# First-tile schedule: routing-key store and load order, the mix plan of the first two tiles, and the order of the gate exponential and the next tile's projection copies

A Trainium2 kernel in raw Bass, reviewed for correctness before it was run.

## The reference

~~~python
import math
import jax
import jax.numpy as jnp
from jax import lax
import numpy as np
D_MODEL = 1024
BATCH = 1
SEQ = 512
DEPTH = 2
MIX_WIDTH = D_MODEL
GDN_HEADS = 4
GDN_DK = D_MODEL // 8
GDN_DV = D_MODEL // 8
GDN_CONV = 4
GDN_CHUNK = 64
GDN_QK = GDN_HEADS * GDN_DK
GDN_V = GDN_HEADS * GDN_DV
SC_WIDTH = D_MODEL // 4
SC_CONV = 3
DIFF_HEADS = 4
DIFF_DV = D_MODEL // 16
DIFF_DQK = DIFF_DV // 2
DIFF_QK = DIFF_HEADS * 2 * DIFF_DQK
DIFF_V = DIFF_HEADS * DIFF_DV
ATTN_BLOCK = 128
REL_BUCKETS = 32
REL_MAX_DIST = 128
PEER_HEADS = 8
PEER_KEYS = 128
PEER_EXPERTS = PEER_KEYS * PEER_KEYS
PEER_TOPK = 16
PEER_DKEY = D_MODEL // 4
PEER_BLOCK = 128
EPS = 1e-6
IN_SPLITS = (GDN_QK, GDN_QK, GDN_V, GDN_V, GDN_HEADS, GDN_HEADS,
             SC_WIDTH, SC_WIDTH, SC_WIDTH,
             DIFF_QK, DIFF_QK, DIFF_V)
IN_WIDTH = 2 * GDN_QK + 2 * GDN_V + 2 * GDN_HEADS + 3 * SC_WIDTH + 2 * DIFF_QK + DIFF_V
kernel_name = 'hybrid_gdn_shortconv_diffattn_peer'
def rms_norm(x, gain):
    xf = x.astype(jnp.float32)
    y = xf * lax.rsqrt(jnp.mean(xf * xf, axis=-1, keepdims=True) + EPS)
    return (y * gain.astype(jnp.float32)).astype(x.dtype)
def l2_norm(x):
    xf = x.astype(jnp.float32)
    return (xf * lax.rsqrt(jnp.sum(xf * xf, axis=-1, keepdims=True) + EPS)).astype(x.dtype)
def causal_depthwise_conv(x, w):
    width, ch = w.shape
    return lax.conv_general_dilated(
        x, w[:, None, :].astype(x.dtype), window_strides=(1,), padding=[(width - 1, 0)],
        dimension_numbers=('NWC', 'WIO', 'NWC'), feature_group_count=ch)
def gated_delta_rule(q, k, v, g, beta):
    b, s, h, dk = q.shape
    dv = v.shape[-1]
    nc = s // GDN_CHUNK
    f32 = jnp.float32
    def chunks(t):
        t = t.reshape((b, nc, GDN_CHUNK, h) + t.shape[3:])
        return jnp.moveaxis(t, (1, 3), (0, 2))
    qc = chunks(q.astype(f32) * (dk ** -0.5))
    kc = chunks(k.astype(f32))
    vc = chunks(v.astype(f32))
    gc = jnp.cumsum(chunks(g.astype(f32)), axis=-1)
    bc = chunks(beta.astype(f32))
    idx = jnp.arange(GDN_CHUNK)
    tril = idx[:, None] >= idx[None, :]
    strict = idx[:, None] > idx[None, :]
    decay = jnp.exp(jnp.where(tril, gc[..., :, None] - gc[..., None, :], -jnp.inf))
    kb = kc * bc[..., None]
    vb = vc * bc[..., None]
    lower = jnp.where(strict, jnp.einsum('nbhid,nbhjd->nbhij', kb, kc) * decay, 0.0)
    eye = jnp.eye(GDN_CHUNK, dtype=f32)
    tmat = lax.linalg.triangular_solve(eye + lower, jnp.broadcast_to(eye, lower.shape),
                                       left_side=True, lower=True, unit_diagonal=True)
    u = jnp.einsum('nbhij,nbhjd->nbhid', tmat, vb)
    w = jnp.einsum('nbhij,nbhjd->nbhid', tmat, kb * jnp.exp(gc)[..., None])
    qk_intra = jnp.where(tril, jnp.einsum('nbhid,nbhjd->nbhij', qc, kc) * decay, 0.0)
    def step(state, inp):
        q_i, k_i, u_i, w_i, g_i, a_i = inp
        v_new = u_i - jnp.einsum('bhcd,bhde->bhce', w_i, state)
        o = (jnp.einsum('bhcd,bhde->bhce', q_i * jnp.exp(g_i)[..., None], state)
             + jnp.einsum('bhij,bhje->bhie', a_i, v_new))
        g_last = g_i[..., -1]
        state = (state * jnp.exp(g_last)[..., None, None]
                 + jnp.einsum('bhcd,bhce->bhde', k_i * jnp.exp(g_last[..., None] - g_i)[..., None], v_new))
        return state, o
    state0 = jnp.zeros((b, h, dk, dv), f32)
    _, o = lax.scan(step, state0, (qc, kc, u, w, gc, qk_intra))
    return jnp.moveaxis(o, (0, 2), (1, 3)).reshape(b, s, h, dv)
def gdn_mixer(q, k, v, z, b_logit, a_logit, conv_w, a_log, dt_bias, out_norm):
    bsz, s, _ = q.shape
    dt = q.dtype
    qkv = jax.nn.silu(causal_depthwise_conv(jnp.concatenate([q, k, v], axis=-1), conv_w))
    q, k, v = jnp.split(qkv, [GDN_QK, 2 * GDN_QK], axis=-1)
    q = l2_norm(q.reshape(bsz, s, GDN_HEADS, GDN_DK))
    k = l2_norm(k.reshape(bsz, s, GDN_HEADS, GDN_DK))
    v = v.reshape(bsz, s, GDN_HEADS, GDN_DV)
    beta = jax.nn.sigmoid(b_logit.astype(jnp.float32))
    g = -jnp.exp(a_log.astype(jnp.float32)) * jax.nn.softplus(a_logit.astype(jnp.float32) + dt_bias.astype(jnp.float32))
    o = gated_delta_rule(q, k, v, g, beta)
    o = rms_norm(o, out_norm) * jax.nn.silu(z.reshape(bsz, s, GDN_HEADS, GDN_DV).astype(jnp.float32))
    return o.reshape(bsz, s, GDN_V).astype(dt)
def short_conv_mixer(gate_b, gate_c, hx, conv_w):
    return gate_b * causal_depthwise_conv(gate_c * hx, conv_w)
def rel_bucket(rel):
    max_exact = REL_BUCKETS // 2
    n = jnp.maximum(rel, 0)
    large = max_exact + (jnp.log(jnp.maximum(n, max_exact).astype(jnp.float32) / max_exact)
                         / math.log(REL_MAX_DIST / max_exact) * (REL_BUCKETS - max_exact)).astype(jnp.int32)
    large = jnp.minimum(large, REL_BUCKETS - 1)
    return jnp.where(n < max_exact, n, large)
def diff_attention(q, k, v, q_gain, k_gain, lam_params, subln, rel_bias, lambda_init):
    bsz, s, _ = q.shape
    f32 = jnp.float32
    q = rms_norm(q.reshape(bsz, s, DIFF_HEADS, 2, DIFF_DQK), q_gain) * (DIFF_DQK ** -0.5)
    k = rms_norm(k.reshape(bsz, s, DIFF_HEADS, 2, DIFF_DQK), k_gain)
    v = v.reshape(bsz, s, DIFF_HEADS, DIFF_DV)
    lp = lam_params.astype(f32)
    lam = jnp.exp(jnp.sum(lp[0] * lp[1])) - jnp.exp(jnp.sum(lp[2] * lp[3])) + lambda_init
    nqb = s // ATTN_BLOCK
    qb = q.reshape(bsz, nqb, ATTN_BLOCK, DIFF_HEADS, 2, DIFF_DQK).transpose(1, 0, 3, 4, 2, 5)
    kt = k.transpose(0, 2, 3, 1, 4)
    vt = v.transpose(0, 2, 1, 3)
    k_pos = jnp.arange(s)
    def block(args):
        q_blk, i = args
        q_pos = i * ATTN_BLOCK + jnp.arange(ATTN_BLOCK)
        rel = q_pos[:, None] - k_pos[None, :]
        bias = jnp.moveaxis(rel_bias[rel_bucket(rel)], -1, 0).astype(f32)
        logits = jnp.einsum('bhmqd,bhmkd->bhmqk', q_blk, kt).astype(f32) + bias[None, :, None]
        logits = jnp.where(rel >= 0, logits, -jnp.inf)
        p = jax.nn.softmax(logits, axis=-1)
        attn = p[:, :, 0] - lam * p[:, :, 1]
        return jnp.einsum('bhqk,bhkd->bhqd', attn.astype(vt.dtype), vt)
    o = lax.map(block, (qb, jnp.arange(nqb)))
    o = o.transpose(1, 0, 3, 2, 4).reshape(bsz, s, DIFF_HEADS, DIFF_DV)
    o = rms_norm(o, subln) * (1.0 - lambda_init)
    return o.reshape(bsz, s, DIFF_V)
def peer_ffn(x, w_q, sub_keys, u_tab, v_tab):
    bsz, s, d = x.shape
    t = bsz * s
    xf = x.reshape(t, d)
    q = (xf @ w_q).reshape(t, PEER_HEADS, 2, PEER_DKEY // 2)
    scores = jnp.einsum('thpd,hpnd->thpn', q, sub_keys).astype(jnp.float32)
    s_top, i_top = lax.top_k(scores, PEER_TOPK)
    cand = (s_top[:, :, 0, :, None] + s_top[:, :, 1, None, :]).reshape(t, PEER_HEADS, PEER_TOPK * PEER_TOPK)
    cand_idx = (i_top[:, :, 0, :, None] * PEER_KEYS + i_top[:, :, 1, None, :]).reshape(t, PEER_HEADS, PEER_TOPK * PEER_TOPK)
    best, pos = lax.top_k(cand, PEER_TOPK)
    expert_idx = jnp.take_along_axis(cand_idx, pos, axis=-1)
    gates = jax.nn.softmax(best, axis=-1)
    nb = t // PEER_BLOCK
    def block(args):
        x_blk, idx_blk, g_blk = args
        hid = jax.nn.gelu(jnp.einsum('td,thkd->thk', x_blk, u_tab[idx_blk]), approximate=False)
        coef = (g_blk * hid.astype(jnp.float32)).astype(x_blk.dtype)
        return jnp.einsum('thk,thkd->td', coef, v_tab[idx_blk])
    out = lax.map(block, (xf.reshape(nb, PEER_BLOCK, d),
                          expert_idx.reshape(nb, PEER_BLOCK, PEER_HEADS, PEER_TOPK),
                          gates.reshape(nb, PEER_BLOCK, PEER_HEADS, PEER_TOPK)))
    return out.reshape(bsz, s, d)
def setup_inputs(seed: int = 0) -> dict:
    key = jax.random.key(seed)
    ks = jax.random.split(key, 20)
    f32 = jnp.float32
    def nrm(k, shape, scale):
        return jax.random.normal(k, shape, f32) * scale
    dt = jnp.exp(jax.random.uniform(ks[6], (DEPTH, GDN_HEADS), f32, math.log(1e-3), math.log(1e-1)))
    return {
        'x': nrm(ks[0], (BATCH, SEQ, D_MODEL), 1.0),
        'rel_bias': nrm(ks[1], (REL_BUCKETS, DIFF_HEADS), 0.5),
        'attn_norm': 1.0 + nrm(ks[2], (DEPTH, D_MODEL), 0.02),
        'w_in': nrm(ks[3], (DEPTH, D_MODEL, IN_WIDTH), D_MODEL ** -0.5),
        'gdn_conv': nrm(ks[4], (DEPTH, GDN_CONV, 2 * GDN_QK + GDN_V), GDN_CONV ** -0.5),
        'gdn_a_log': jnp.log(jax.random.uniform(ks[5], (DEPTH, GDN_HEADS), f32, 1.0, 16.0)),
        'gdn_dt_bias': dt + jnp.log(-jnp.expm1(-dt)),
        'gdn_out_norm': 1.0 + nrm(ks[7], (DEPTH, GDN_DV), 0.02),
        'sc_conv': nrm(ks[8], (DEPTH, SC_CONV, SC_WIDTH), SC_CONV ** -0.5),
        'diff_q_norm': 1.0 + nrm(ks[9], (DEPTH, DIFF_DQK), 0.02),
        'diff_k_norm': 1.0 + nrm(ks[10], (DEPTH, DIFF_DQK), 0.02),
        'diff_lambda': nrm(ks[11], (DEPTH, 4, DIFF_DQK), 0.1),
        'diff_subln': 1.0 + nrm(ks[12], (DEPTH, DIFF_DV), 0.02),
        'w_out': nrm(ks[13], (DEPTH, MIX_WIDTH, D_MODEL), MIX_WIDTH ** -0.5),
        'ffn_norm': 1.0 + nrm(ks[14], (DEPTH, D_MODEL), 0.02),
        'peer_wq': nrm(ks[15], (DEPTH, D_MODEL, PEER_HEADS * PEER_DKEY), D_MODEL ** -0.5),
        'peer_keys': nrm(ks[16], (DEPTH, PEER_HEADS, 2, PEER_KEYS, PEER_DKEY // 2), (PEER_DKEY // 2) ** -0.5),
        'peer_u': nrm(ks[17], (DEPTH, PEER_EXPERTS, D_MODEL), D_MODEL ** -0.5),
        'peer_v': nrm(ks[18], (DEPTH, PEER_EXPERTS, D_MODEL), 0.25),
    }
def reference(x, rel_bias, attn_norm, w_in, gdn_conv, gdn_a_log, gdn_dt_bias, gdn_out_norm,
              sc_conv, diff_q_norm, diff_k_norm, diff_lambda, diff_subln, w_out, ffn_norm,
              peer_wq, peer_keys, peer_u, peer_v):
    offsets = np.cumsum(IN_SPLITS)[:-1].tolist()
    h = x
    for l in range(DEPTH):
        lambda_init = 0.8 - 0.6 * math.exp(-0.3 * l)
        n = rms_norm(h, attn_norm[l])
        proj = n @ w_in[l]
        gq, gk, gv, gz, gb, ga, sb, sc, sh, dq, dk, dv = jnp.split(proj, offsets, axis=-1)
        y_gdn = gdn_mixer(gq, gk, gv, gz, gb, ga, gdn_conv[l], gdn_a_log[l], gdn_dt_bias[l], gdn_out_norm[l])
        y_sc = short_conv_mixer(sb, sc, sh, sc_conv[l])
        y_diff = diff_attention(dq, dk, dv, diff_q_norm[l], diff_k_norm[l], diff_lambda[l],
                                diff_subln[l], rel_bias, lambda_init)
        mixed = jnp.concatenate([y_gdn.astype(h.dtype), y_sc.astype(h.dtype), y_diff.astype(h.dtype)], axis=-1)
        h = h + mixed @ w_out[l]
        h = h + peer_ffn(rms_norm(h, ffn_norm[l]), peer_wq[l], peer_keys[l], peer_u[l], peer_v[l])
    return h
_drawn_inputs = setup_inputs
def setup_inputs(seed=0):
    import zlib
    import numpy as np
    out = dict(_drawn_inputs(seed))
    spreads = {}
    factors = {'gdn_out_norm': 3.085, 'diff_q_norm': 3.234, 'diff_k_norm': 3.213, 'diff_subln': 3.407}
    for name, (base, spread) in spreads.items():
        noise = np.random.default_rng([zlib.crc32(name.encode()), seed]).standard_normal(out[name].shape)
        drawn = base * np.exp(spread * noise) if base else spread * noise
        out[name] = jnp.asarray(drawn.astype(out[name].dtype))
    for name, factor in factors.items():
        out[name] = (out[name] * factor).astype(out[name].dtype)
    return out
~~~

## The kernel before

This version passed the check below.

Parts that the change does not touch are left out, as marked.

~~~python
import math
from contextlib import ExitStack
import concourse.bass as bass
import numpy as np
from concourse import mybir
P = 128
D = 1024
SEQ = 512
DEPTH = 2
TILES = SEQ // P
PAIRS = DEPTH * TILES
KC = D // P
EPS = 1e-6
GH = 4
TAPS = 4
SC_TAPS = 3
IN_W = 3592
C_Z, C_B, C_A, C_SC, C_DQ, C_DV = 1536, 2048, 2052, 2056, 2824, 3336
BLK = IN_W // 8
BUCKETS = 32
MASK_ROW = BUCKETS
ROWS_OH = 64
MASKED = -1e30
GW = 1024
STRIP = 512
STRIP_IN = 640
EXPERTS = 16384
TOPK = 16
PH = 8
K = PH * TOPK
UNIT = 4
HALF = K // 2
NV = HALF // UNIT
SLOTS = 15
HELD = (('wq', 0, 0), ('wq', 0, 2), ('wq', 0, 4), ('wq', 0, 6), ('wq', 1, 0), ('wq', 1, 2), ('wq', 1, 4), ('wq', 1, 6))
LEVELS = 7
WSLOTS = 4
PG, PA, P_CW, P_SW, P_ON, P_QG, P_SUB, P_NA, P_DT, P_LAM = 0, 1024, 1032, 1080, 1086, 1214, 1278, 1342, 1346, 1350
P_W = 1351
MODE = ("solo", "follow") + ("lead", "follow") * 3
FRONT = {0: (0,), 2: (2, 3), 4: (4, 5), 6: (6, 7)}
BACK = {0: (1,)}
TAILS = {t: (t,) for t in range(PAIRS)}
# ... lines 44 to 47 left out
WIDE = 2
PIECES = 8
PIECE = KC // PIECES * WIDE * 512
OUT_ORDER = (4, 5, 0, 1, 2, 3, 6, 7)
# ... lines 52 to 62 left out
def order_of_banks(t):
# ... lines 64 to 66 left out
    out += [f"{n}.{t}" for n in ("gcum", "grow") if t == 0]
    out += [f"xT{i}.{t}" for i in range(3)]
    out += banks_of("pj", 2, front) + banks_of("pj", 3, front)
    out += [f"{n}.{t}" for n in
            ([] if t == 0 else ["sT0", "sT1", "gcum", "grow"])
            + ["cN0", "cN1", "cN2", "qhT", "khT", "kbT", "kk", "qk"] + (["sT0", "sT1"] if t == 0 else []) + ([] if opens(t) else ["qgT"]) + ["X0"]
            + [f"{n}{m}" for m in range(1, LEVELS - 1) for n in ("X", "D", "DT")] + ["dT", "X6", "DT6"]
            + ([] if opens(t) else ["wT"]) + ["vn", "oo", "sn", "lg00", "lg01", "yT", "lg10", "lg11"]
            + [n for h in range(2) for n in (f"aT{h}", f"lg{h+2}0", f"lg{h+2}1", f"pv{h}")] + ["aT2", "pv2", "aT3", "pv3", "zT"]]
    tails = TAILS[t]
    out += banks_of("op", 0, tails) if t else []
    out += [f"mT{i}.{k}" for k in tails for i in range(2)]
    for part in score_parts(t):
        out += [f"wq{i}.{k}" for g in groups_of(part) for k in tails for i in part if i in blocks_of(g)]
        out += [f"{n}{i}.{k}" for k in tails for n in ("qT", "sc") for i in part]
    out += [f"nT{i}.{k}" for k in back_of(t) for i in range(2)]
    out += [n for g in range(4) for n in banks_of("pj", g, back_of(t))]
# ... lines 84 to 93 left out
BANKS = 4
WEIGHTS = [(t, kind, g, who) for t in range(PAIRS) for kind, g, who in weights_of(t)]
FIRST_ITEM = {(kind, g, k): PIECES * i for i, (t, kind, g, who) in enumerate(WEIGHTS) for k in who}
PRODUCT = {banks_of(kind, g, who)[-1]: PIECES * i + PIECES for i, (t, kind, g, who) in enumerate(WEIGHTS)}
HELD_AT = {}
# ... lines 99 to 102 left out
EARLY = 5 * PIECES
# ... lines 104 to 118 left out
LOADS, ARRIVES = buffers()
ALL_BANKS = [n for t in range(PAIRS) for n in order_of_banks(t)]
BANK = {n: (i % BANKS, i // BANKS + 1) for i, n in enumerate(ALL_BANKS)}
FIRST_OUT = banks_of("op", 0, TAILS[0])
BANK.update({"ba.0": (BANKS + 1, 1), FIRST_OUT[0]: (BANKS, 1), FIRST_OUT[1]: (BANKS + 1, 2)})
FULL = {}
_seen = [0] * (BANKS + len(FIRST_OUT))
for _n in ALL_BANKS + ["ba.0"] + FIRST_OUT:
    _seen[BANK[_n][0]] += _n not in PRODUCT
    FULL[_n] = _seen[BANK[_n][0]]
TIMES = {"mx_ready": LEVELS, "eg_ready": 3, "gate_arg": 2, "g_ready": 2, "lg_ready": 8, "exp_ready": 8, "attn_ready": 4,
         "gates_arg": 2, "gates_exp": 2, "gelu_ready": 2, "gated": 2, "coef_ready": 2, "idx_ready": 2, "idxR_ready": 2}
def nth(name, k, i=1):
    return TIMES.get(name, 1) * k + i
SELECT = ""
PLAN = {
    0: 'sc:N r9:U r10:UUUUUUUUUUUUUUUUUUUUUUUUUUUUUUUUUUUUUU r11:RUU r12:UU r13:UU r14:UU r15:UU r16:UUU r17:UUU r18:UUU r19:UUU r20:UUU r21:G',
    1: 'n0:C n1:VV pj3:V xT:UU pj4:UU pj5:VUUU pj6:VUU pj7:V conv:UUV cN:UUV kbT:UUUUV X0:UV L1:UUV L2:UUV L3:UV L4:UV L5:UU L6:RUUU wT:UUV vn:UUU sn:V y:U pv3:UUUU op0:U op1:UUUUUU wq0:UUUUUUUUUUUU wq1:UUU wq2:UUU sc:G r2:C r3:V r6:V r9:V r12:V r14:V r15:NU r18:V r20:R',
    2: 'n0:UU n1:UUUUUUUUUUUUUU pj0:UUU pj1:UUVU pj2:UUUUUU pj3:UUUUVUUUUUUUUUUU xT:UUUUUUU pj5:UUUUUUUU pj6:UUUUU pj7:UUUUUU cN:UUVUV kbT:GVU X0:UV L1:UUV L2:UUUU L3:UV L4:UUV L5:UV L6:CUUUUS wT:UUV vn:UUUU sn:V y:VU at1:V at2:UV at3:V pv3:UUU op0:UUU op1:VUUURUUU nm:V wq0:UUUUUUUU wq1:UUUUUU wq2:UU wq3:UUU r2:N r3:V r4:VV r5:VVG r9:C r10:V r11:V r13:V r14:V r15:UUU r16:V r17:V r18:V r20:U turn:U',
    3: 'n0:UUVU pj3:UU xT:URV pj4:V pj6:U pj7:UU conv:VUU cN:UUV kbT:UUUUVUUUUU X0:UV L1:UVUUUUU L2:VUUUUUUU L3:U L4:UUUUUUUU L5:UUVUUUUU L6:UUUV wT:UVUUUUUUUU vn:SUGU sn:C y:UUUVV at1:V at2:UVVR at3:UUUU pv3:UUUVUU op0:UUU op1:UUUUUU wq0:UUUUUUU wq1:UU wq2:UUUUUUUU wq3:UUUUUUUUUUUUU sc:UUUUU r0:V r2:VVV r6:V r7:V r9:VVV r11:GV r13:C r15:V r17:V r19:VV r20:N turn:U',
    4: 'n0:UU n1:UUUUUUU pj0:UUUUUUUUUUUU pj1:UUUUUUUUUUU pj2:UUUUUUUUUUUUUUU pj3:UUU xT:UUU pj4:UUUUUUU pj5:UUUUUUUUU pj6:UUUUUUU pj7:GVUU conv:VU cN:VU kbT:VV X0:URV L1:UUU L2:V L3:V L4:V L5:VU L6:VUU wT:UCUUUVUUS vn:VUUUUU sn:UU y:UUVV at1:UV at2:V at3:UU pv3:U op0:UU op1:VV wq0:UUUUUUU wq1:U wq2:UU wq3:UUUU sc:URUUUU r1:V r3:NV r4:G r5:V r6:V r7:VVC r9:VV r12:VV r14:U r17:UUV r18:VUU r19:UUU r20:V r21:V turn:U',
    5: 'n0:V n1:U pj0:UUUUU pj2:UUUUU pj3:UUU xT:UV pj4:UUU pj5:U pj6:VUU pj7:U conv:RU cN:UUUVV kbT:VUUUU X0:UUUUV L1:UUU L2:VUUUU L3:UUVU L4:UUU L5:UU L6:UUUUVUV wT:GUUS vn:CUUUU sn:UV y:UUUUVUUV pv3:UUUUUUU op0:UUUUUUUUUUU op1:UUUVVU wq0:UUUUUUUUUUUUUUUUUU wq1:UUU wq2:UUUUU wq3:UUU sc:U r4:VV r6:V r9:VV r10:VV r12:GV r13:R r14:CV r16:V r17:V r18:VN r19:V r21:V turn:U',
    6: 'n0:V n1:UUUUUUUUUUU pj0:UUUUU pj1:RVU pj2:UUUUUUUU pj3:UUUUUU xT:UUUUUUUUU pj4:UUUU pj5:UUU pj6:UUUUUU pj7:UUUUUUUU cN:VUV kbT:V X0:VUV L1:GUU L2:UVUUU L3:UV L4:V L5:VUU L6:CUVU wT:VUUSU vn:UVUU sn:V y:UV at1:V at2:UV at3:U pv3:UUUUUUU op0:UUUU op1:UUUUUU wq0:UUU wq1:UUUUUUUUU wq2:UUUUU wq3:UUUUUUUUU sc:VU r2:VV r3:VV r5:R r6:V r9:GVV r10:V r12:V r13:N r14:U r15:C r16:VUVV r19:U turn:U',
    7: 'n0:UUU n1:VU pj1:U pj2:UV pj3:UUUUUUUU pj4:VU pj5:UUU pj6:UU pj7:VUUU conv:VUUUUU cN:UUV kbT:UUUVUU X0:R L1:UUUUUUUUV L2:VUUU L3:V L4:UUUV L5:UVVUUUUUU L6:UUU wT:UUUU vn:GUUUU sn:CV y:SUUUV at1:VVV at2:UVV at3:U pv3:UUUV op0:UUUU op1:UUUUUUVUU nm:UU wq0:UUUU wq1:UUUUUUUUU wq2:UUUUUUUUU wq3:UVU sc:UUV r0:V r1:UVUU r2:UVUV r4:VURU r5:G r6:VUUCV r8:VVN r9:VV r10:VUVUUUUU r11:UU r12:UUUUUURU r13:UUUUV r14:UUVUU r15:UUUUVU r16:UUVUUU r17:UUVUUUUUU r18:UU r19:VUUVUUUUUU r20:UUV r21:UUUUUUUUUUUU turn:UUUUUU',
    8: 'end:UUUUUUUGUVUCVUUSUVUUVUUUUUVURUVVUVVVUUVUVUUUUUVVUUUUVUUUUUUUUUUUUUUUVUUUUGUUUUCVVVVVVVVVVVSVVVVVV',
}
def schedule():
    out, row = {}, 0
    per_tile = {"U": K, "V": 2 * NV, "R": 2, "G": 2, "C": 2, "S": 1, "N": 1}
    n = dict.fromkeys(per_tile, 0)
    for t in range(PAIRS + 1):
        out[t] = []
        for part in PLAN[t].split():
# ... lines 152 to 158 left out
ORDER = schedule()
ROWS = [(kind, k, n) for t in ORDER for _, kind, k, n, _ in ORDER[t] for _ in range({"U": 1, "V": UNIT}.get(kind, 0))]
OUTPUT_AT = {"lg0": (0, 1, 2, 3), "y": (4, 5), "pv0": (6,), "pv1": (7,), "pv3": (8, 9, 10, 11)}
STRIPS_AT = {"kbT": 0, "X0": 1, "D1": 2, "D2": 3}
STRIPS_BACK = {"X0": 0, "L1": 1, "L2": 2, "L3": 3}
KEYS_AT = {"L4": (0,), "D4": (1,), "D5": (2,), "D6": (3,), "wT": (4,), "nm": (5, 6, 7)}
KEYS_BACK = {"L6": (0, 1), "wT": (2,), "vn": (3,), "y": (4,), "mT": (5, 6, 7)}
QUARTER = P // UNIT
WBUFS = 4
AHEAD = 2
def build(nc, x, rel_bias, attn_norm, w_in, gdn_conv, gdn_a_log, gdn_dt_bias, gdn_out_norm, sc_conv, diff_q_norm,
          diff_k_norm, diff_lambda, diff_subln, w_out, ffn_norm, peer_wq, peer_keys, peer_u, peer_v,
          bucket_onehot, out, strip_scr, keys_scr, par_scr, proj_scr):
    f32, i32, u32 = mybir.dt.float32, mybir.dt.int32, mybir.dt.uint32
    ALU = mybir.AluOpType
    ACT = mybir.ActivationFunctionType
    AX = mybir.AxisListType.X
    ctx = ExitStack()
    with ctx:
        def sb(name, cols, dt=f32):
            return ctx.enter_context(nc.sbuf_tensor(name, [P, cols], dt))
        def sem(name):
            return ctx.enter_context(nc.semaphore(name))
# ... lines 182 to 184 left out
        par1, lam2, taps, sctaps, keys_in = ring[:, 0:P_W], ring[:, 2368:2624], ring[:, 2688:4224], ring[:, 4224:4480], ring[:, 4480:8576]
        bucket_of, bias_of, bias_wide, sketch, keys_out = ring[:, 8576:9600], ring[:, 9600:9604], ring[:, 9664:10176], ring[:, 10240:10896], ring[:, 11008:15104]
        sT_first, xs_first, gates_w, gates_in = ring[:, 1408:2176], ring[:, 2176:2436], ring[:, 15104:15168], ring[:, 15168:15176]
        gbc_first, ya_first, yb_first = ring[:, 2688:3200], ring[:, 3200:3456], ring[:, 3456:3712]
# ... lines 189 to 208 left out
        work = [ctx.enter_context(nc.psum_tensor(f"work{b}", [P, 512], f32)) for b in range(BANKS)]
        accs = ctx.enter_context(nc.psum_tensor("accs", [P, D], f32))
        n2U = ctx.enter_context(nc.psum_tensor("n2U", [P, D], f32))
# ... lines 212 to 214 left out
        S = {n: sem(n) for n in (
# ... lines 216 to 220 left out
            "dve_chain", "par_loaded", "keys_loaded", "gates_arg", "gates_exp", "gelu_ready", "gated", "coef_ready")}
        full = [sem(f"bank_full{b}") for b in range(BANKS + len(FIRST_OUT))]
        free = [sem(f"bank_free{b}") for b in range(BANKS + len(FIRST_OUT))]
        row_in = [sem(f"row{r}") for r in range(SLOTS)]
        idx_first = sem("idx_first")
        usedU, usedV, idx_ready, idxR_ready, blocks_ready = sem("usedU"), sem("usedV"), sem("idx_ready"), sem("idxR_ready"), sem("blocks_ready")
        wrow = [sem(f"weights{i}") for i in range(WSLOTS)]
        held_in = [sem(f"held{i}") for i in range(len(HELD))]
        w_used = sem("w_used")
        act_end, pe_end, step_go, dve_drained, drained_tick = sem("act_end"), sem("pe_end"), sem("step_go"), sem("dve_drained"), sem("pool_tick")
        out_done, out_ready = sem("out_done"), sem("out_ready")
        pro_load, pro_bias, pro_misc, pro_pool, pro_dve, pro_pe, pro_scr, pro_done = (sem(n) for n in (
            "pro_load", "pro_bias", "pro_misc", "pro_pool", "pro_dve", "pro_pe", "pro_scr", "pro_done"))
        pro_key, pro_keyT, pro_act, pro_exp, pro_lam = (sem(n) for n in ("pro_key", "pro_keyT", "pro_act", "pro_exp", "pro_lam"))
        pro_strip, pro_gain, pro_taps, pro_rest = sem("pro_strip"), sem("pro_gain"), sem("pro_taps"), sem("pro_rest")
        pro_gates = sem("pro_gates")
        pro_chain, met, pro_ffn = sem("pro_chain"), sem("steps_met"), sem("pro_ffn")
        def v3(ap, b, c):
            return ap.rearrange("p (b c) -> p b c", b=b, c=c)
        def rep(ap, axis, n):
            s = list(ap.shape)
            return ap.unsqueeze(axis).to_broadcast(s[:axis] + [n] + s[axis:])
        def layer(j):
            return j // TILES
        def cut(ap, size, i):
            return ap[:, i * size:(i + 1) * size]
        conv_x, conv_y, sT, xs = ar[:, 0:1572], ar[:, 1572:3108], ar[:, 3108:3876], ar[:, 0:260]
        sq, kb, qhT, khT, kbT, qgT = ar[:, 0:1024], ar[:, 1024:1536], ar[:, 1536:2048], ar[:, 2048:2560], ar[:, 2560:3072], ar[:, 3072:3584]
        mxb, tm, mxa, xm, lt, et = ar[:, 0:512], ar[:, 512:1024], qhT, khT, kbT, ar[:, 3584:4096]
        ttm = proj[:, 0:512]
        gbc, nwT, vnew, osb = proj[:, 0:512], mxb, xm, mxa
# ... lines 252 to 307 left out
        def _(sp):
            h3, x3 = hbuf[:].rearrange("p (t d) -> p t d", t=TILES), x[0].rearrange("(t p) d -> p t d", p=P)
            sp.dma_start(h3[:, 0:1], x3[:, 0:1]).then_inc(pro_load, 16)
            sp.dma_start(par[:, PA:PA + KC], attn_norm[0].rearrange("(k p) -> p k", p=P), allow_slow_non_contiguous=True).then_inc(pro_gain, 16)
            sp.dma_start(bucket_of[0:ROWS_OH], bucket_onehot).then_inc(pro_bias, 16)
            sp.dma_start(bias_of[0:BUCKETS], rel_bias).then_inc(pro_bias, 16)
            def tables():
                sp.wait_ge(pro_act, 8)
                for h in range(4):
                    sp.dma_start(strip_scr[h][:, 0:STRIP_IN], keys_out[:, h * GW:h * GW + STRIP_IN]).then_inc(pro_scr, 16)
                sp.wait_ge(pro_scr, 16 * 4)
                for h in range(4):
                    src = strip_scr[h].rearrange("p n -> (p n)")[127:127 + P * (GW - 1)].rearrange("(p n) -> p n", n=GW - 1)[:, 0:STRIP]
                    sp.dma_start(strip[:, h * STRIP:(h + 1) * STRIP], src).then_inc(pro_strip, 16)
                sp.wait_ge(pro_done, 1)
                sp.wait_ge(pro_ffn, 32)
                sp.dma_start(par_scr[1], par1).then_inc(pro_scr, 16)
            for i in range(PIECES * len(WEIGHTS)):
                t, kind, g, who = WEIGHTS[i // PIECES]
                k0 = OUT_ORDER[i % PIECES] if kind == "op" else i % PIECES
                if i == 4 * PIECES:
                    sp.dma_start(v3(keys_in, 32, P), peer_keys.rearrange("l h p n d -> n (l h p) d")).then_inc(pro_key, 16)
                    sp.dma_start(h3[:, 1:TILES], x3[:, 1:TILES]).then_inc(pro_rest, 16)
                if i == EARLY:
                    tables()
                if i not in LOADS:
                    continue
                b, last = LOADS[i]
                if last is not None:
                    sp.wait_ge(w_used, last + 1)
                src, n = {"pj": (w_in_d, WIDE * BLK), "op": (w_out_d, WIDE * 512), "wq": (wq_d, WIDE * 512)}[kind]
                sp.dma_start(wslot(i, n), src[layer(who[0]):layer(who[0]) + 1, :, k0:k0 + KC // PIECES, n * g:n * g + n].rearrange("o p k n -> p (o k) n")
                             ).then_inc((wrow + held_in)[b], 16)
            out_d = out[0].rearrange("(t p) d -> p t d", p=P)
            sp.wait_ge(out_ready, 1)
            sp.dma_start(out_d[:, 0:TILES - 1], h3[:, 0:TILES - 1]).then_inc(out_done, 16)
            sp.wait_ge(out_ready, 2)
            sp.dma_start(out_d[:, TILES - 1:TILES], h3[:, TILES - 1:TILES]).then_inc(out_done, 16)
            sp.wait_ge(out_done, 32)
        @block.gpsimd
        def _(pool):
# ... lines 349 to 366 left out
            link(nc.gpsimd.memset(shist, 0.0))
            for l in range(DEPTH):
                if l:
                    pool.dma_start(par_of(l)[:, PA:PA + KC], attn_norm[l].rearrange("(k p) -> p k", p=P), allow_slow_non_contiguous=True).then_inc(pro_misc, 16)
# ... lines 371 to 378 left out
            pool.wait_ge(pro_done, 1)
            for l in range(DEPTH):
                pool.dma_start(par_of(l)[:, PG:PG + D], ffn_norm[l].partition_broadcast(P)).then_inc(pro_ffn, 16)
            seen = {"U": 0, "V": 0}
# ... lines 383 to 412 left out
        def _(act):
# ... lines 414 to 452 left out
            def front(t, mix):
                lead = len(front_of(t)) > 1
                mix("n0")
                for k in front_of(t):
                    if k % 2:
                        mix("n1")
                    act.wait_ge(S["h1_copied"], k + 1 - (k > 1))
                    first_norm(k, n2A[:] if k % 2 else proj[:, 0:1024], proj[:, 2048:3072] if k % 2 else proj[:, 1024:2048])
                if not lead:
                    mix("n1")
                if t == TILES:
                    act.wait_ge(S["par_loaded"], 16)
# ... lines 465 to 467 left out
            def stage_a(t, mix):
# ... lines 469 to 484 left out
                def turned_in():
                    for i in range(3):
                        empty(f"xT{i}.{k}", v3(conv_x, 12, 131)[:, 4 * i:4 * i + 4, 3:131], 512, src=lambda w: v3(w[:], 4, P))
                def silus():
                    act.wait_ge(S["conv_done"], nth("conv_done", k))
# ... lines 490 to 492 left out
                def levels():
                    mix("X0")
                    for m in range(1, LEVELS):
                        mix(f"L{m}")
# ... lines 497 to 505 left out
                        got(f"X{m}.{k}", xm)
                    mix("wT")
                    if not opens(k):
                        empty(f"wT.{k}", nwT, 512, scale=-1.0)
                    got(f"vn.{k}", vnew)
                    mix("vn")
                    got(f"oo.{k}", osb)
                    root(4)
                    mix("sn")
                    table(ACT.Exp)
                    got(f"yT.{k}", nT[:, 0:512])
# ... lines 517 to 529 left out
                    table(ACT.Sqrt)
                    empty(f"pv3.{k}", od[:, 192:256], 64, scale=lrec[:, 6:7])
                    mix("pv3")
                    root(4)
                    empty(f"zT.{k}", nT[:, 768:1024], 256)
                if t == 0:
# ... lines 536 to 549 left out
                    proj_out(2)
                    b, o = BANK[f"pj4.{k}"]
                    act.wait_ge(free[b], o)
                    silu_z()
                    for i in range(2):
                        got(f"cN{i}.{k}", proj[:, 512 * i:512 * i + 512])
                    table(ACT.Sqrt)
                    root(8)
# ... lines 558 to 560 left out
                    got(f"khT.{k}", khT)
                    got(f"kbT.{k}", kbT)
                    got(f"sT0.{k}", sT_first[:, 0:512])
                    empty(f"sT1.{k}", sT_first[:, 512:768], 256)
# ... lines 565 to 568 left out
                turned_in()
                mix("xT")
                proj_out(2)
                act.wait_ge(S["gate_arg"], nth("gate_arg", k))
# ... lines 573 to 580 left out
                empty(f"sT1.{k}", sT[:, 512:768], 256)
                mix("conv")
                decays()
                decay_exps()
                for i in range(3):
                    got(f"cN{i}.{k}", proj[:, 512 * i:512 * i + 512])
                mix("cN")
                root(8)
                mix("kbT")
                got(f"qhT.{k}", qhT)
                got(f"khT.{k}", khT)
                got(f"kbT.{k}", kbT)
                if not opens(k):
                    got(f"qgT.{k}", qgT)
                levels()
            turns = [0]
            def stage_t(t, mix):
                tails = TAILS[t]
                mix("op0")
                mix("op1")
                act.wait_ge(w_used, PRODUCT[f"op1.{tails[-1]}"])
                def keys_load():
                    act.dma_start(keysT, keys_scr[layer(t):layer(t) + 1].rearrange("o p n -> p (o n)")).then_inc(S["keys_loaded"], 16)
                if t:
                    keys_load()
                mix("nm")
                for k in tails:
                    act.wait_ge(S["h2_copied"], nth("h2_copied", k))
                    nc.scalar.activation(junk, n2(k)[:], ACT.Square, accum_out=ssq[:, 0:1]).then_inc(S["ssq2_ready"], 1)
                    root(1)
                if t == 0:
                    prepare("mT")
                    act.wait_ge(pro_keyT, 8)
                    for l in range(DEPTH):
                        act.dma_start(keys_scr[l], keys_out[:, 2048 * l:2048 * l + 2048]).then_inc(pro_scr, 16)
                for k in tails:
                    for i in range(2):
                        got(f"mT{i}.{k}", nT[:, 512 * i:512 * i + 512])
                for k in back_of(t):
                    act.wait_ge(pro_rest, 16)
                    first_norm(k, hbuf[:, k * D:(k + 1) * D], projB[:, 0:D])
                    act.wait_ge(S["normed1"], nth("normed1", k))
                if t == 0:
                    act.wait_ge(pro_scr, 16 * 7)
                    keys_load()
                for part in score_parts(t):
                    for g in groups_of(part):
                        for i in part:
                            if i in blocks_of(g):
                                mix(f"wq{i}")
                        for k in tails:
                            for i in part:
                                if i in blocks_of(g):
                                    got(f"wq{i}.{k}", raw(k)[:, 512 * i:512 * i + 512])
                    for k in tails:
                        for i in part:
                            got(f"qT{i}.{k}", qTp[:, 512 * i:512 * i + 512])
                        for i in part:
                            got(f"sc{i}.{k}", raw(k)[:, 512 * i:512 * i + 512])
                mix("sc")
                def second_out(g):
                    for f in back_of(t):
                        for b in blocks_of(g):
                            empty(f"pj{b}.{f}", raw(f)[:, b * BLK:(b + 1) * BLK], BLK)
                for f in back_of(t):
                    for i in range(2):
                        got_normed(f"nT{i}.{f}", nT[:, 512 * i:512 * i + 512], i)
                if t == TILES - 1:
                    act.wait_ge(S["normed2"], nth("normed2", t))
                    act.dma_start(par[:], par_scr[1:2].rearrange("o p n -> p (o n)")).then_inc(S["par_loaded"], 16)
                for k in tails:
                    r = "rs"[len(tails) > 1 and k == tails[-1]]
                    for c in range(2):
                        for i in range(8):
                            mix(f"{r}{11 * c + i}")
                        second_out(2 * c)
                        act.wait_ge(S["gates_arg"], nth("gates_arg", k, c + 1))
                        b = best_of(k)[:, HALF * c:HALF * c + HALF]
                        nc.scalar.activation(b, b, ACT.Exp).then_inc(S["gates_exp"], 1)
                        for i in range(8, 11):
                            mix(f"{r}{11 * c + i}")
                        second_out(2 * c + 1)
            def by_quarter(dst, src, c):
                for q in range(UNIT):
                    for o in range(UNIT):
                        ins = nc.scalar.activation(halves(dst, c)[quarter(o), q, :], src[quarter(q), columns(c, o)], ACT.Copy)
                return ins
            def row_numbers(k, c):
                if k:
                    act.wait_ge(usedV, 2 * NV * (k - 1) + NV * (c + 1))
                act.wait_ge(idx_ready, nth("idx_ready", k, c + 1))
                by_quarter(idxR[:], idxU[k % 2], c).then_inc(idxR_ready, 1)
            def coefs(k, c):
                act.wait_ge(S["gated"], nth("gated", k, c + 1))
                by_quarter(coefR[:], hid, c).then_inc(S["coef_ready"], 1)
# ... lines 676 to 679 left out
            def exps():
                act.wait_ge(pro_misc, 16 * 17)
                for l in range(DEPTH):
                    na = par_of(l)[:, P_NA:P_NA + 4]
                    nc.scalar.activation(na, na, ACT.Exp).then_inc(pro_exp, 1)
                act.wait_ge(pro_lam, 1)
                nc.scalar.activation(small[:, 0:4], small[:, 0:4], ACT.Exp).then_inc(pro_exp, 1)
            def strips_out(h):
                for i in (2 * h, 2 * h + 1):
                    n = (512, STRIP_IN - 512)[i % 2]
                    act.wait_ge(pro_pe, i + 1)
                    nc.scalar.activation(keys_out[:, 512 * i:512 * i + n], idle[i % 4][:, 0:n], ACT.Copy).then_inc(pro_act, 1)
            def keys_back(i):
                if i == 0:
                    act.wait_ge(pro_scr, 16 * 4)
                act.wait_ge(pro_pe, 9 + i)
                nc.scalar.activation(keys_out[:, 512 * i:512 * i + 512], acc[i % 2], ACT.Copy).then_inc(pro_keyT, 1)
            def prepare(name):
                if name in STRIPS_BACK:
# ... lines 699 to 701 left out
            def table(function):
                nc.scalar.activation(spare[:, 1:2], spare[:, 0:1], function)
            act.dma_start(v3(gates_w, KC, 8), w_in_d[0:1, :, :, C_B:C_B + 8].rearrange("o p k n -> p (o k) n")).then_inc(pro_gates, 16)
            act.wait_ge(pro_pool, 1)
            table(ACT.Square)
# ... lines 707 to 733 left out
        def _(pe):
# ... lines 735 to 790 left out
            def stage_a(t, mix):
                k, X, front = t, raw(t), front_of(t)
                mix("n0")
                mix("n1")
                for f in front:
                    pe.wait_ge(S["normed1"], nth("normed1", f))
# ... lines 797 to 801 left out
                def turned_in():
# ... lines 803 to 805 left out
                    for i in range(3):
                        flip(f"xT{i}.{k}", blocks(X[:, 512 * i:512 * i + 512], 4))
                def short_in():
                    for f in front:
# ... lines 810 to 820 left out
                def first_two():
                    pe.wait_ge(S["silu_done"], 1)
                    for i in range(2):
                        flip(f"cN{i}.{k}", blocks(conv_y[:, 512 * i:512 * i + 512], 4))
                if t == 0:
                    product("pj", 0, front, first_left, BLK)
# ... lines 827 to 834 left out
                else:
                    for b in range(8):
# ... lines 837 to 839 left out
                        if b == 3:
                            turned_in()
                            mix("xT")
                    short_in()
                    mix("conv")
                    decays(gbc)
                    pe.wait_ge(S["silu_done"], nth("silu_done", k))
                    for i in range(3):
                        flip(f"cN{i}.{k}", blocks(conv_y[:, 512 * i:512 * i + 512], 4))
                    mix("cN")
                pe.wait_ge(S["qk_scaled"], nth("qk_scaled", k))
                flip(f"qhT.{k}", blocks(qn, 4))
                flip(f"khT.{k}", blocks(kn, 4))
                pe.wait_ge(S["kb_ready"], nth("kb_ready", k))
                flip(f"kbT.{k}", blocks(kb, 4))
                mix("kbT")
                for n in ("qhT", "khT", "kbT"):
                    out_of(f"{n}.{k}")
                heads(f"kk.{k}", [(khT[:, h * P:(h + 1) * P], kbT[:, h * P:(h + 1) * P]) for h in range(GH)])
                heads(f"qk.{k}", [(khT[:, h * P:(h + 1) * P], qhT[:, h * P:(h + 1) * P]) for h in range(GH)])
                if t == 0:
# ... lines 861 to 864 left out
                pe.wait_ge(S["mx_ready"], nth("mx_ready", k))
                heads(f"X0.{k}", [(mxa[:, h * P:(h + 1) * P], ident[:]) for h in range(GH)])
                mix("X0")
                for m in range(1, LEVELS):
                    mx = (mxa, mxb)[m % 2]
# ... lines 870 to 872 left out
                    pe.wait_ge(S["mx_ready"], nth("mx_ready", k, m + 1))
                    out_of(f"D{m-1}.{k}" if m > 1 else f"X0.{k}")
                    heads(f"X{m}.{k}", [(mx[:, h * P:(h + 1) * P], tm[:, h * P:(h + 1) * P]) for h in range(GH)])
                    mix(f"L{m}")
# ... lines 877 to 888 left out
                if not opens(k):
                    heads(f"wT.{k}", [(kb[:, h * P:(h + 1) * P], ttm[:, h * P:(h + 1) * P]) for h in range(GH)])
                mix("wT")
                if not opens(k):
                    out_of(f"wT.{k}")
                    out_of(f"qgT.{k}")
                w = fill(f"vn.{k}")
                for h in range(GH):
                    s = slice(h * P, (h + 1) * P)
                    ins = nc.tensor.matmul(w[:, s], ttm[:, s], vb[:, s], start=True, stop=opens(k))
                    if not opens(k):
                        ins = nc.tensor.matmul(w[:, s], nwT[:, s], state[:, s], start=False, stop=True)
                filled(f"vn.{k}", ins)
                mix("vn")
                out_of(f"vn.{k}")
                pe.wait_ge(S["at_ready"], nth("at_ready", k))
                w = fill(f"oo.{k}")
# ... lines 906 to 910 left out
                filled(f"oo.{k}", ins)
                heads(f"sn.{k}", [(kn[:, h * P:(h + 1) * P], vnew[:, h * P:(h + 1) * P]) for h in range(GH)])
                mix("sn")
                out_of(f"dT.{k}")
                pe.wait_ge(S["kv_stored"], nth("kv_stored", k))
# ... lines 916 to 940 left out
                for h in range(4):
# ... lines 942 to 947 left out
                    if t == 0 and h < 2:
                        prepare(f"pv{h}")
                mix("pv3")
                pe.wait_ge(S["yd_ready"], nth("yd_ready", k))
                flip(f"zT.{k}", blocks(od, 2))
            def stage_t(t, mix):
# ... lines 954 to 973 left out
                for part in score_parts(t):
# ... lines 975 to 978 left out
                    for k in tails:
# ... lines 980 to 983 left out
                        for i in part:
                            out_of(f"qT{i}.{k}")
                            heads(f"sc{i}.{k}", [(qTp[:, 512 * i + a * P:512 * i + (a + 1) * P], keysT[:, 512 * i + a * P:512 * i + (a + 1) * P]) for a in range(4)])
                mix("sc")
                for f in back_of(t):
                    pe.wait_ge(S["normed1"], nth("normed1", f))
# ... lines 990 to 998 left out
            def gate_columns():
                pe.wait_ge(pro_gates, 16)
                w = fill("ba.0")
                for kc in range(KC):
# ... lines 1003 to 1023 left out
            def key_columns(i):
# ... lines 1025 to 1027 left out
                if i >= 2:
                    pe.wait_ge(pro_keyT, i - 1)
                for a in range(4):
                    b = 4 * i + a
# ... lines 1032 to 1075 left out
        def _(dve):
            count = {}
            V = nc.vector
# ... lines 1079 to 1133 left out
            def stage_a(t, mix):
# ... lines 1135 to 1137 left out
                if front:
                    link(V.tensor_copy(proj[:, 0:1024], cut(hbuf, D, jj)), "h1_copied")
                mix("n0")
                x3, y3, t3 = v3(conv_x, 12, 131), v3(conv_y, 12, P), v3(X[:, 0:1536], 12, P)
                link(V.tensor_copy(x3[:, :, 0:3], v3(hist, 12, 3)))
                for f in front:
# ... lines 1144 to 1146 left out
                    first_norm(f, at, at)
                mix("n1")
                cw = v3(par[:, P_CW:P_CW + 48], 12, TAPS)
                def tap(t):
# ... lines 1151 to 1203 left out
                if t == 0:
# ... lines 1205 to 1209 left out
                    for i in range(3):
                        emptied(f"xT{i}.{k}")
                    tap_first()
                    for i in range(1, TAPS):
# ... lines 1214 to 1217 left out
                else:
                    for b in range(4):
                        mix(f"pj{b}")
                    for i in range(3):
                        emptied(f"xT{i}.{k}")
                    if k == TILES:
                        dve.wait_ge(S["par_loaded"], 16)
                    tap_first()
                    tap(1)
                    mix("xT")
                    mix("pj4")
                    if front:
                        emptied(f"pj4.{k}")
                    gate_args(X[:, C_A:C_A + 4])
                    tap(2)
                    mix("pj5")
                    gate_one()
                    tap(3)
                    mix("pj6")
                    gate_out(gbc)
                    keep_tail()
                    mix("pj7")
                    short_first()
                    short_rest()
                    mix("conv")
                    decays()
                    mix("cN")
                    unit_rows()
                    scaled_values()
                    mix("kbT")
                dve.wait_ge(S["eg_ready"], nth("eg_ready", k, 3))
                filled(f"qhT.{k}")
# ... lines 1250 to 1522 left out
_INS = ["x", "rel_bias", "attn_norm", "w_in", "gdn_conv", "gdn_a_log", "gdn_dt_bias", "gdn_out_norm", "sc_conv", "diff_q_norm",
# ... lines 1524 to 1535 left out
def kernel(**inputs):
# ... lines 1537 to 1542 left out
    for name in _INS + ["bucket_onehot"]:
        a = _np.ascontiguousarray(inputs[name] if name in inputs else _bucket_onehot())
        arrays[f"in_{name}"] = a
        args.append(nc.dram_tensor(f"in_{name}", a.shape, _mybir.dt.from_np(a.dtype), kind="ExternalInput").ap())
    args.append(nc.dram_tensor("out_0", (1, SEQ, D), _mybir.dt.float32, kind="ExternalOutput").ap())
    args.append(nc.dram_tensor("strip_scr", (4, P, GW), _mybir.dt.float32).ap())
    args.append(nc.dram_tensor("keys_scr", (DEPTH, P, 2048), _mybir.dt.float32).ap())
    args.append(nc.dram_tensor("par_scr", (DEPTH, P, P_W), _mybir.dt.float32).ap())
    args.append(nc.dram_tensor("proj_scr", (P, IN_W), _mybir.dt.float32).ap())
# ... lines 1552 to 1555 left out
~~~

## The change

The change shortens the first tile. The layer-0 half of the transposed PEER keys goes to DRAM from the sync queue as soon as its four blocks exist, so the scalar queue can load `keysT` right after the output product instead of just before the scores. The layer-1 half is still stored later by the scalar queue. The gate exponential is issued ahead of the second tile's first projection copies, and the `U`/`V` slots of plan rows 0 and 1 are spread again to suit the new timing.

~~~diff
--- before.py
+++ after.py
@@ -131,10 +131,10 @@
 def nth(name, k, i=1):
     return TIMES.get(name, 1) * k + i
 SELECT = ""
 PLAN = {
-    0: 'sc:N r9:U r10:UUUUUUUUUUUUUUUUUUUUUUUUUUUUUUUUUUUUUU r11:RUU r12:UU r13:UU r14:UU r15:UU r16:UUU r17:UUU r18:UUU r19:UUU r20:UUU r21:G',
-    1: 'n0:C n1:VV pj3:V xT:UU pj4:UU pj5:VUUU pj6:VUU pj7:V conv:UUV cN:UUV kbT:UUUUV X0:UV L1:UUV L2:UUV L3:UV L4:UV L5:UU L6:RUUU wT:UUV vn:UUU sn:V y:U pv3:UUUU op0:U op1:UUUUUU wq0:UUUUUUUUUUUU wq1:UUU wq2:UUU sc:G r2:C r3:V r6:V r9:V r12:V r14:V r15:NU r18:V r20:R',
+    0: 'sc:N r9:U r10:UUUUUUUUUUUUUU r11:RUUUUUU r12:UUUUUU r13:UUUUUU r14:UUUUU r15:UUUUU r16:UUUUU r17:UUUUU r18:UUUUU r19:UUUUU r20:U r21:G',
+    1: 'xT:C pj5:V pj6:VUU pj7:UU conv:VU cN:UUUU kbT:VUUU X0:VU L1:UV L2:UU L3:UV L4:UV L5:UUV L6:RUV wT:UUV vn:UU sn:V y:UV at1:UV at2:UV at3:V pv3:UUUU op1:UUUUUU wq0:UUUUUUUUUUUUUUUU wq1:UUU wq2:UUU wq3:UUUU sc:G r2:C r3:V r6:V r9:V r12:V r14:V r15:NU r18:V r20:R',
     2: 'n0:UU n1:UUUUUUUUUUUUUU pj0:UUU pj1:UUVU pj2:UUUUUU pj3:UUUUVUUUUUUUUUUU xT:UUUUUUU pj5:UUUUUUUU pj6:UUUUU pj7:UUUUUU cN:UUVUV kbT:GVU X0:UV L1:UUV L2:UUUU L3:UV L4:UUV L5:UV L6:CUUUUS wT:UUV vn:UUUU sn:V y:VU at1:V at2:UV at3:V pv3:UUU op0:UUU op1:VUUURUUU nm:V wq0:UUUUUUUU wq1:UUUUUU wq2:UU wq3:UUU r2:N r3:V r4:VV r5:VVG r9:C r10:V r11:V r13:V r14:V r15:UUU r16:V r17:V r18:V r20:U turn:U',
     3: 'n0:UUVU pj3:UU xT:URV pj4:V pj6:U pj7:UU conv:VUU cN:UUV kbT:UUUUVUUUUU X0:UV L1:UVUUUUU L2:VUUUUUUU L3:U L4:UUUUUUUU L5:UUVUUUUU L6:UUUV wT:UVUUUUUUUU vn:SUGU sn:C y:UUUVV at1:V at2:UVVR at3:UUUU pv3:UUUVUU op0:UUU op1:UUUUUU wq0:UUUUUUU wq1:UU wq2:UUUUUUUU wq3:UUUUUUUUUUUUU sc:UUUUU r0:V r2:VVV r6:V r7:V r9:VVV r11:GV r13:C r15:V r17:V r19:VV r20:N turn:U',
     4: 'n0:UU n1:UUUUUUU pj0:UUUUUUUUUUUU pj1:UUUUUUUUUUU pj2:UUUUUUUUUUUUUUU pj3:UUU xT:UUU pj4:UUUUUUU pj5:UUUUUUUUU pj6:UUUUUUU pj7:GVUU conv:VU cN:VU kbT:VV X0:URV L1:UUU L2:V L3:V L4:V L5:VU L6:VUU wT:UCUUUVUUS vn:VUUUUU sn:UU y:UUVV at1:UV at2:V at3:UU pv3:U op0:UU op1:VV wq0:UUUUUUU wq1:U wq2:UU wq3:UUUU sc:URUUUU r1:V r3:NV r4:G r5:V r6:V r7:VVC r9:VV r12:VV r14:U r17:UUV r18:VUU r19:UUU r20:V r21:V turn:U',
     5: 'n0:V n1:U pj0:UUUUU pj2:UUUUU pj3:UUU xT:UV pj4:UUU pj5:U pj6:VUU pj7:U conv:RU cN:UUUVV kbT:VUUUU X0:UUUUV L1:UUU L2:VUUUU L3:UUVU L4:UUU L5:UU L6:UUUUVUV wT:GUUS vn:CUUUU sn:UV y:UUUUVUUV pv3:UUUUUUU op0:UUUUUUUUUUU op1:UUUVVU wq0:UUUUUUUUUUUUUUUUUU wq1:UUU wq2:UUUUU wq3:UUU sc:U r4:VV r6:V r9:VV r10:VV r12:GV r13:R r14:CV r16:V r17:V r18:VN r19:V r21:V turn:U',
@@ -232,9 +232,9 @@
         pro_load, pro_bias, pro_misc, pro_pool, pro_dve, pro_pe, pro_scr, pro_done = (sem(n) for n in (
             "pro_load", "pro_bias", "pro_misc", "pro_pool", "pro_dve", "pro_pe", "pro_scr", "pro_done"))
         pro_key, pro_keyT, pro_act, pro_exp, pro_lam = (sem(n) for n in ("pro_key", "pro_keyT", "pro_act", "pro_exp", "pro_lam"))
         pro_strip, pro_gain, pro_taps, pro_rest = sem("pro_strip"), sem("pro_gain"), sem("pro_taps"), sem("pro_rest")
-        pro_gates = sem("pro_gates")
+        pro_gates, pro_keys0 = sem("pro_gates"), sem("pro_keys0")
         pro_chain, met, pro_ffn = sem("pro_chain"), sem("steps_met"), sem("pro_ffn")
         def v3(ap, b, c):
             return ap.rearrange("p (b c) -> p b c", b=b, c=c)
         def rep(ap, axis, n):
@@ -321,8 +321,10 @@
                     sp.dma_start(strip[:, h * STRIP:(h + 1) * STRIP], src).then_inc(pro_strip, 16)
                 sp.wait_ge(pro_done, 1)
                 sp.wait_ge(pro_ffn, 32)
                 sp.dma_start(par_scr[1], par1).then_inc(pro_scr, 16)
+                sp.wait_ge(pro_keyT, 4)
+                sp.dma_start(keys_scr[0], keys_out[:, 0:2048]).then_inc(pro_keys0, 16)
             for i in range(PIECES * len(WEIGHTS)):
                 t, kind, g, who = WEIGHTS[i // PIECES]
                 k0 = OUT_ORDER[i % PIECES] if kind == "op" else i % PIECES
                 if i == 4 * PIECES:
@@ -600,30 +602,29 @@
                 mix("op1")
                 act.wait_ge(w_used, PRODUCT[f"op1.{tails[-1]}"])
                 def keys_load():
                     act.dma_start(keysT, keys_scr[layer(t):layer(t) + 1].rearrange("o p n -> p (o n)")).then_inc(S["keys_loaded"], 16)
-                if t:
-                    keys_load()
+                if t == 0:
+                    act.wait_ge(pro_keys0, 16)
+                keys_load()
                 mix("nm")
                 for k in tails:
                     act.wait_ge(S["h2_copied"], nth("h2_copied", k))
                     nc.scalar.activation(junk, n2(k)[:], ACT.Square, accum_out=ssq[:, 0:1]).then_inc(S["ssq2_ready"], 1)
                     root(1)
                 if t == 0:
                     prepare("mT")
                     act.wait_ge(pro_keyT, 8)
-                    for l in range(DEPTH):
-                        act.dma_start(keys_scr[l], keys_out[:, 2048 * l:2048 * l + 2048]).then_inc(pro_scr, 16)
+                    act.dma_start(keys_scr[1], keys_out[:, 2048:4096]).then_inc(pro_scr, 16)
                 for k in tails:
                     for i in range(2):
                         got(f"mT{i}.{k}", nT[:, 512 * i:512 * i + 512])
                 for k in back_of(t):
                     act.wait_ge(pro_rest, 16)
                     first_norm(k, hbuf[:, k * D:(k + 1) * D], projB[:, 0:D])
                     act.wait_ge(S["normed1"], nth("normed1", k))
                 if t == 0:
-                    act.wait_ge(pro_scr, 16 * 7)
-                    keys_load()
+                    act.wait_ge(pro_scr, 16 * 6)
                 for part in score_parts(t):
                     for g in groups_of(part):
                         for i in part:
                             if i in blocks_of(g):
@@ -652,12 +653,15 @@
                     r = "rs"[len(tails) > 1 and k == tails[-1]]
                     for c in range(2):
                         for i in range(8):
                             mix(f"{r}{11 * c + i}")
-                        second_out(2 * c)
+                        if c:
+                            second_out(2)
                         act.wait_ge(S["gates_arg"], nth("gates_arg", k, c + 1))
                         b = best_of(k)[:, HALF * c:HALF * c + HALF]
                         nc.scalar.activation(b, b, ACT.Exp).then_inc(S["gates_exp"], 1)
+                        if c == 0:
+                            second_out(0)
                         for i in range(8, 11):
                             mix(f"{r}{11 * c + i}")
                         second_out(2 * c + 1)
             def by_quarter(dst, src, c):
~~~

## The check

The check is the build for the chip, then a run in the instruction-level simulator with its race detector on. The run must end, and the outputs must be finite and agree with the reference within bounds. The ways it can end:

A. it passes
B. a data race: two accesses to the same memory (SBUF, PSUM or DRAM) that nothing orders, a PSUM bank conflict among them
C. a semaphore race: a wait that different increments can meet, or an increment or clear that is not ordered with a wait and can change what the wait sees
D. deadlock or hang: instructions wait on each other for ever, whether the build finds the cycle, the simulator stops, or the run times out
E. NaN or inf turns up in an output or on the way
F. wrong values: finite, but they differ from the reference by more than the check allows
G. a read of memory that was never written or still holds another tile's data, or an access out of bounds
H. the build refuses the kernel: no space, an operand or instruction that the hardware rules do not allow, or a check of the builder such as low-precision accumulation
I. the chip stops the program with an error

## The review, before the run

**keys_scr[0], DRAM.** Sync writes it after `sp.wait_ge(pro_keyT, 4)`. Only `keys_back` raises `pro_keyT`, one per block and in order on the scalar engine. A count of 4 therefore means columns 0 to 2047 of `keys_out` are written, which is exactly the slice stored. The reader is `keys_load`, behind `act.wait_ge(pro_keys0, 16)`. That semaphore has one producer and one wait, and a full 16 means the data has landed (the Trainium skill, "DMA: Bandwidth & Descriptors"). Later blocks write from column 2048 up. Safe.

**keys_scr[1].** It is stored after `pro_keyT` reaches 8 and first read at t = 4. The scalar engine has by then passed `act.wait_ge(pro_scr, 16 * 6)`.

**pro_scr counts.** There are four strips (64), `par_scr` (80) and `keys_scr[1]` (96). The wait of 96 needs every increment. No other increment can meet the earlier wait for 64. `par_scr` is issued after sync's own wait for 64, and `keys_scr[1]` comes after `keys_back(0)`, which waits for 64 itself.

**Ring reuse.** `keys_out` and `par1` lie in the ring that later takes gathered rows. Sync's stores must finish first. The scalar engine waits for both `pro_keys0` and `pro_scr` 96 before its first `got(f"wq...")`. Scores, top-k, indices and gathers all follow from those copies. The order that used to run through `keys_load` still holds.

**Deadlock through sync.** The new wait holds back every load from i = 40 on. Items 0–31 are the four `pj` groups and 32–39 the `op` product, so what waits is `wq` and later. `pro_keyT` reaches 4 at "vn" of stage A (`KEYS_BACK`: L6 gives 0 and 1, wT gives 2, vn gives 3). PE's transposes for these (`KEYS_AT` L4 to D6) read `keys_in`, issued at i = 32. No `wq` weight is needed before "vn", so there is no cycle.

`pro_done` and `pro_ffn` now also stand before the scalar engine's "nm". The `pro_done` increment is not shown. The ffn gain is needed for the second norm and should be released in the prologue. A release that came only after `ssq2_ready` would hang, but that is unlikely.

**keysT at t = 0.** The load moves to the place every t > 0 already uses, behind `act.wait_ge(w_used, PRODUCT[...])`. Whatever the buffer shares with stage A is retired there as for other tiles. Work peculiar to t = 0 after that point is `keys_back(5..7)` into the ring, and `first_norm` from `hbuf` into `projB`. Neither shown target is `keysT`, but its placement and the vector side are not shown. This place deserves the least trust. `keys_loaded` still rises once per tile.

**second_out(0).** `back_of` is non-empty only at t = 0. The scalar engine now waits for `gates_arg` before copying out pj0 and pj1. PE may stall for a bank meanwhile, but the first-half routing reads scores already copied to `raw(0)`. The order of copies per bank is unchanged.

**Plan counts.**
- Row 0 `U`: 1+14+6+6+6+5+25+1 = 64, as before.
- Row 1 `U` before `sc:G`: 64 in both versions. `r15` keeps its one.
- Row 1 `V`: 16 before the second `C`, then 6, making 22 in both.
- `R`, `G`, `C` and `N` keep their numbers.
- First `C` at "xT" precedes the first `V` at pj5 and the first second-half `U` at pj6. `R` at L6 precedes the `V` at r3.
- "at1" to "at3" and "wq3" already occur in row 2.
- At "xT" the scalar engine has copied `xT0..2` before waiting for `gated`, so the vector engine can reach its own mix point.

**Semaphore supply.** One more is added. The declarations shown, with room for the hidden names, stay under the 256 on the core, of which some are reserved (the Trainium skill, overview).

**Numerics.** The same operations run on the same data. Only order changes.

Chances: A 0.84, B 0.06, C 0.01, D 0.05, E 0.01, F 0.01, G 0.01, H 0.01, I 0.00.

Forecast: A

## The result

The version passed the check. It also gave the right result on a Trainium2 chip.

## An earlier try

An earlier version of this change failed with a data race:

~~~text
RaceCondition: Single-core race (core 0)
WRITE(ring) without proper synchronization with prior op READ(ring) that updates pro_scr to 96, but this WRITE only waited on pro_scr >= 80. Both are SDMA packets (numbered per (queue, engine) ring, over the whole run, in the order their producers registered them): prior is packets on HWDGE queue of Activation (qActDynamicHW) engines 0,1,2,3,4,5,6,7,8,9,10,11,12,13,14,15 (#2 on engine 0); current is packets on SWDGE queue 0 (qPoolDynamic) engines 0,1,2,3,4,5,6,7,8,9,10,11,12,13,14,15 (#31 on engine 0): different DMA queues, and nothing but a waited semaphore orders packets across queues. Remed [cut]
Prior Instruction I-8373 : ACT DMACopy wait:S[pro_keyT]>=8 out=[dt.float32@keys_scr_set+262144:[[2048, 128], [1, 2048]]] in=[dt.float32@ring_set+13056:[[15360, 128], [1, 2048]]] queue=qActDynamicHW mode=Copy oob_is_err=True cce_op=AluOpType.bypass single_packet=False ant_dge_precooked=True  update:S[pro_scr]+=16
[cut]
~~~

From that version to this one:

~~~diff
--- before.py
+++ after.py
@@ -616,18 +616,20 @@
                     act.wait_ge(pro_keyT, 8)
                     act.dma_start(keys_scr[1], keys_out[:, 2048:4096]).then_inc(pro_scr, 16)
                 for k in tails:
                     for i in range(2):
                         got(f"mT{i}.{k}", nT[:, 512 * i:512 * i + 512])
                 for k in back_of(t):
                     act.wait_ge(pro_rest, 16)
                     first_norm(k, hbuf[:, k * D:(k + 1) * D], projB[:, 0:D])
                     act.wait_ge(S["normed1"], nth("normed1", k))
+                if t == 0:
+                    act.wait_ge(pro_scr, 16 * 6)
                 for part in score_parts(t):
                     for g in groups_of(part):
                         for i in part:
                             if i in blocks_of(g):
                                 mix(f"wq{i}")
                         for k in tails:
                             for i in part:
                                 if i in blocks_of(g):
                                     got(f"wq{i}.{k}", raw(k)[:, 512 * i:512 * i + 512])
~~~

## Which parts matter

Each of these was run through the same check:

- the change without its part at lines 325 to 605 (from `for i in range(PIECES * len(WEIGHTS)):`) of the kernel before: deadlocked ("DeadlockException: Deadlock detected! / simulate(): machine quiescent with 29 timeline(s) still parked — deadlock: /   core 0 I-12062: parked on SemWait { wait: SyncWait { sync_type: semaphore, id: 138, ant_name: Some("keys_loaded"), wait_mode: sem_ge_imm, wait_value: Some(16), wait_reg: None }, receive_overhead_ns: 12 }")
- the change without its part at lines 614 to 615 (from `for l in range(DEPTH):`) of the kernel before: failed with a semaphore race ("SemaphoreRace: Activation (I-8385) waits for semaphore $203 pro_scr >= 96, which can be met by Activation (I-8373) (incremented it to 96) and also by Activation (I-8374) (incremented it to 112): on hardware the wait may pass after either.")

## Why

**Ring columns read by the layer-1 store.** `keys_out` is `ring[:, 11008:15104]`, so `act.dma_start(keys_scr[1], keys_out[:, 2048:4096])` reads ring columns 13056 to 15103. The gathered rows later land in the same ring. The old code kept the two apart with `act.wait_ge(pro_scr, 16 * 7)` in front of the late `keys_load()`. Moving the load up takes away the reason for a wait there, but not the need for it.

The earlier try decides this. It had no wait at that place. The detector then reported a write to the ring on `qPoolDynamic` against the read by I-8373. That is the layer-1 store: its source offset is 13056 and it raises `pro_scr` to 96. The write had only waited for 80. No wait for 80 is among the printed lines, so where it comes from is open.

The present version puts `act.wait_ge(pro_scr, 16 * 6)` before the score parts. It stands ahead of the first `got(f"wq{i}.{k}", ...)`. Row indices are made from the scores, so this wait orders the gathers that follow the tile's routing behind the store.

**The value 96.** The increments are four strips (64), `par_scr[1]` (80) and `keys_scr[1]` (96). The wait needs all of them, so it says that each has landed. With the old two-pass loop of stores kept, the run failed with a semaphore race: I-8373 brings the count to 96, I-8374 to 112, and either can meet the wait. Taking the layer-0 store off the scalar queue and lowering seven to six therefore belong together.

**The layer-0 half.** Sync waits for `pro_keyT` to reach 4, stores columns 0 to 2047 and raises `pro_keys0`. Only that store raises it, and the scalar engine waits for 16 before `keys_load()`. That orders `keys_back` before the store, and the store before the load. The same wait also puts sync's read of the ring before the later gathers. A slip such as `pro_keyT` at 3 would let the store read a block not yet written (not run).

**Where `keysT` is loaded.** The early `keys_load()` is now unconditional and the late one is gone. The run without the sync store and the early load deadlocked, with a timeline parked on `keys_loaded` at 16. In that variant `if t:` is back, so nothing loads for t = 0. In code order the score products that read `keysT` for t = 0 come first, then the scalar engine's `got(f"sc{i}.{k}", ...)` for t = 0, then `stage_t` for t = 1 with its load. The message does not name the parked engine and the wait is not among the printed lines. The likely reading is that the t = 0 products wait for a load that comes only after their own results are copied.

**Sync held back.** The new sync wait stands before items 40 and up. As far as the printed lines show (`weights_of` is not among them), stage A of t = 0 needs only items 0 to 39, so `pro_keyT` can reach 4 without those loads. The run ended, so there is no cycle through `pro_done` or `pro_ffn` either.

**Gate exponential and plan.** `second_out(0)` moved behind an activation on `best_of(k)`. The order of bank copies stays as it was. The plan rows keep their totals of each letter. Neither part was run alone.

The evidence does not settle which of the remaining waits is the only guard of its buffer. Nor does it show what else would have failed in the earlier try after the first report.

## On a chip

The simulator pass covers the orderings its detector models. The Trainium skill's DMA page says that the ordering an author has between dependent DMAs is a wait for the full completion count, and that sharing a queue or engine is no substitute; the code's waits for `pro_keys0` and `pro_scr` rest on that. The version also gave the right result on a Trainium2 chip, but a right run alone would not prove an ordering.

## The review in hindsight

The review was right, and the step that decided it was "Ring reuse". It says: "The scalar engine waits for both `pro_keys0` and `pro_scr` 96 before its first `got(f"wq...")`." The earlier try lacked exactly the second of these waits and raced in that ring. The count under "pro_scr counts" ("The wait of 96 needs every increment") was also borne out, since the run with a seventh increment failed with a semaphore race on that wait.

One emphasis can be added. The review gave the least trust to the placement of `keysT`, a fair doubt, since that buffer's placement is not shown and no run tested it on its own. The earlier try shows that the ring depends on the wait for 96. The review rightly said that the order "still holds", but not that nothing else on the printed lines replaces the wait.

## What to carry to other kernels

When a DMA load is moved earlier, look at what its old wait ordered besides the load itself. A wait for a store may also be the only thing that keeps a later write off the store's source buffer. When a DMA's increment moves to another semaphore, recount every wait on the old one: a wait below the full total can be met by different DMAs where nothing orders them.
